# A change to a kernel

A Trainium2 kernel in Tile. Each change is traced through the code before it is run; then its result is given, and at the end why.

## The inputs

From the reference program:

~~~python
D_MODEL = 2048
BATCH = 1
SEQ = 256
DEPTH = 2
DEC_BATCH = 1
DEC_SEQ = 32
PAST_LEN = 256
CHUNK = 64
Q_BLOCK = 128
N_MIXERS = 2
N_RG = (DEPTH + 1) // 2
N_ATTN = DEPTH // 2
D_RNN = D_MODEL
RG_BLOCKS = 16
RG_BLK = D_RNN // RG_BLOCKS
RG_CONV_W = 4
RG_C = 8.0
N_HEADS = 8
HEAD_DIM = D_MODEL // (2 * N_HEADS)
D_ATT = 2 * N_HEADS * HEAD_DIM
D_FF = 5632
FFN_CONV_W = 3
EPS = 1e-6
NEG_INF = -1e30
kernel_name = "hybrid_rglru_diffattn_convffn_stream_step"
_drawn_inputs = setup_inputs
def setup_inputs(seed: int = 0) -> dict:
    key = jax.random.key(seed)
    ks = jax.random.split(key, 32)
    f32 = jnp.float32
    nrm = lambda k, shape, s: jax.random.normal(k, shape, f32) * s
    u_lam = jax.random.uniform(ks[13], (N_RG, D_RNN), f32, minval=0.9, maxval=0.999)
    return {
        "x_prompt": nrm(ks[0], (BATCH, SEQ, D_MODEL), 1.0),
        "x_sample": nrm(ks[1], (DEC_BATCH, DEC_SEQ, D_MODEL), 1.0),
        "state_rglru_conv": nrm(ks[2], (N_RG, DEC_BATCH, RG_CONV_W - 1, D_RNN), 1.0),
        "state_rglru_h": nrm(ks[3], (N_RG, DEC_BATCH, D_RNN), 0.5),
        "cache_attn_k": nrm(ks[4], (N_ATTN, DEC_BATCH, PAST_LEN, 2 * N_HEADS, HEAD_DIM), 1.0),
        "cache_attn_v": nrm(ks[5], (N_ATTN, DEC_BATCH, PAST_LEN, N_HEADS, 2 * HEAD_DIM), 1.0),
        "state_ffn_conv": nrm(ks[6], (DEPTH, DEC_BATCH, FFN_CONV_W - 1, 2 * D_FF), 1.0),
        "rg_norm": 1.0 + nrm(ks[7], (N_RG, D_MODEL), 0.02),
        "rg_w_in": nrm(ks[8], (N_RG, D_MODEL, 2 * D_RNN), D_MODEL ** -0.5),
        "rg_conv_w": nrm(ks[9], (N_RG, RG_CONV_W, D_RNN), RG_CONV_W ** -0.5),
        "rg_conv_b": nrm(ks[10], (N_RG, D_RNN), 0.01),
        "rg_gate_w": nrm(ks[11], (N_RG, RG_BLOCKS, RG_BLK, 2 * RG_BLK), RG_BLK ** -0.5),
        "rg_gate_b": nrm(ks[12], (N_RG, RG_BLOCKS, 2 * RG_BLK), 0.01),
        "rg_log_lambda": jnp.log(u_lam) - jnp.log1p(-u_lam),
        "rg_w_out": nrm(ks[14], (N_RG, D_RNN, D_MODEL), D_RNN ** -0.5),
        "at_norm": 1.0 + nrm(ks[15], (N_ATTN, D_MODEL), 0.02),
        "at_w_qkv": nrm(ks[16], (N_ATTN, D_MODEL, 3 * D_ATT), D_MODEL ** -0.5),
        "at_lambda": nrm(ks[17], (N_ATTN, 4, HEAD_DIM), 0.1),
        "at_subln": 1.0 + nrm(ks[18], (N_ATTN, 2 * HEAD_DIM), 0.02),
        "at_w_out": nrm(ks[19], (N_ATTN, D_ATT, D_MODEL), D_ATT ** -0.5),
        "ffn_norm": 1.0 + nrm(ks[20], (DEPTH, D_MODEL), 0.02),
        "ffn_w_up": nrm(ks[21], (DEPTH, D_MODEL, 2 * D_FF), D_MODEL ** -0.5),
        "ffn_conv_w": nrm(ks[22], (DEPTH, FFN_CONV_W, 2 * D_FF), FFN_CONV_W ** -0.5),
        "ffn_conv_b": nrm(ks[23], (DEPTH, 2 * D_FF), 0.01),
        "ffn_w_down": nrm(ks[24], (DEPTH, D_FF, D_MODEL), D_FF ** -0.5),
        "final_norm": 1.0 + nrm(ks[25], (D_MODEL,), 0.02),
    }
def setup_inputs(seed=0):
    import zlib
    import numpy as np
    out = dict(_drawn_inputs(seed))
    spreads = {}
    factors = {'rg_gate_b': 8.0,
     'at_norm': 2.732,
     'at_subln': 5.736,
     'ffn_conv_b': 4.666,
     'final_norm': 2.722}
    for name, (base, spread) in spreads.items():
        noise = np.random.default_rng([zlib.crc32(name.encode()), seed]).standard_normal(out[name].shape)
        drawn = base * np.exp(spread * noise) if base else spread * noise
        out[name] = __import__('jax').numpy.asarray(drawn.astype(out[name].dtype))
    for name, factor in factors.items():
        out[name] = (out[name] * factor).astype(out[name].dtype)
    return out
~~~

## The kernel

This version passes the check below. Parts that the changes do not touch are left out, as marked.

~~~python
import math
from contextlib import ExitStack
import numpy as np
import concourse.bacc as bacc
import concourse.bass as bass
import concourse.tile as tile
from concourse import bass_utils, mybir
from concourse.masks import make_identity
F32 = mybir.dt.float32
F32R = mybir.dt.float32r
I32 = mybir.dt.int32
AF = mybir.ActivationFunctionType
OP = mybir.AluOpType
AX = mybir.AxisListType
P = 128
D = 2048
NS, NP = 32, 256
T = NS + NP
KC = D // P
DFF = 5632
NF = DFF // P
HALF = NF // 2
NH = 8
EPS = 1e-6
NEG = -1e30
LAM0 = 0.8 - 0.6 * math.exp(-0.3 * 1)
SCALE = 128.0 ** -0.5
REC_W = 296
REC_N = 292
REC_P = 36
UP_W = 292
UP_N = 290
UP_P = 34
RG_COLS = {}
FF_COLS = {}
def _cols(table, parts):
    off = 0
    for name, n in parts:
        table[name] = (off, n)
        off += n
    return off
N_RG = _cols(RG_COLS, [("cw", 4 * KC), ("cb", KC), ("gb", 2 * KC), ("ll", KC),
                       ("h0", KC), ("hist", 3 * KC), ("an", KC), ("sub", 2), ("fin", KC)])
N_FF = _cols(FF_COLS, [("n0", KC), ("n1", KC)]
             + [(f"{k}{l}", n * 2 * NF) for l in range(2) for k, n in (("w", 3), ("b", 1), ("h", 2))])
class Stream:
    def __init__(self):
        self.units = []
        self.pending = []
        self.done = set()
        self.seq = 0
    def at(self, due, fn):
        self.pending.append((due, self.seq, fn))
        self.seq += 1
    def chain(self, base, *stages):
        if stages:
            lag, fn = stages[0]
            def run():
                fn()
                self.chain(base, *stages[1:])
            self.at(base + lag, run)
    def run_due(self, now):
        while True:
            ready = [e for e in self.pending if e[0] <= now]
            if not ready:
                return
            e = min(ready, key=lambda a: (a[0], a[1]))
            self.pending.remove(e)
            e[2]()
    def force(self, keys):
        while any(k not in self.done for k in keys):
            e = min(self.pending, key=lambda a: (a[0], a[1]))
            self.pending.remove(e)
            e[2]()
def trunk(ctx, tc, d, prefetch=5, ahead=3):
    nc = tc.nc
    S = Stream()
    const = ctx.enter_context(tc.tile_pool(name="const", bufs=1))
    main = ctx.enter_context(tc.tile_pool(name="main", bufs=1))
    wpool = ctx.enter_context(tc.tile_pool(name="wpool", bufs=4))
    com = ctx.enter_context(tc.tile_pool(name="com", bufs=2))
    pacc = ctx.enter_context(tc.tile_pool(name="pacc", bufs=4, space=bass.MemoryType.PSUM))
    psS = ctx.enter_context(tc.tile_pool(name="psS", bufs=1, space=bass.MemoryType.PSUM))
    psA = ctx.enter_context(tc.tile_pool(name="psA", bufs=2, space=bass.MemoryType.PSUM))
    x0 = main.tile([P, KC + 2 * T], F32, tag="x0", name="x0")
    xx = [x0[:, KC:]] + [main.tile([P, 2 * T], F32, tag=f"x{c}", name=f"x{c}") for c in range(1, KC // 2)]
    x = [xx[c // 2][:, (c % 2) * T:(c % 2 + 1) * T] for c in range(KC)]
    xh = [main.tile([P, T], F32R, tag=f"xh{c}", name=f"xh{c}") for c in range(KC)]
    xl = [main.tile([P, T], F32R, tag=f"xl{c}", name=f"xl{c}") for c in range(KC)]
    Hh = [main.tile([P, T], F32R, tag=f"Hh{c}", name=f"Hh{c}") for c in range(KC)]
    Hl = [main.tile([P, T], F32R, tag=f"Hl{c}", name=f"Hl{c}") for c in range(KC)]
    crg = const.tile([P, N_RG], F32, tag="crg", name="crg")
    cff = const.tile([P, N_FF], F32, tag="cff", name="cff")
    ones = const.tile([P, P], F32, tag="ones", name="ones")
    ones_r = const.tile([P, P], F32R, tag="ones_r", name="ones_r")
    ident = const.tile([P, P], F32, tag="ident", name="ident")
    lam = const.tile([P, 4], F32, tag="lam", name="lam")
    spc = const.tile([P, 5, KC], F32, tag="spc", name="spc")
    subc = const.tile([P, 2], F32, tag="subc", name="subc")
    st_conv = const.tile([P, KC, 2, 3], F32, tag="st_conv", name="st_conv")
    st_h = const.tile([P, KC, 2], F32, tag="st_h", name="st_h")
    st_ff = const.tile([P, 2 * NF, 2, 2], F32, tag="st_ff", name="st_ff")
    def rg(name, i, n=1):
        o = RG_COLS[name][0] + i
        return crg[:, o:o + n]
    def ff(name, i, n=1):
        o = FF_COLS[name][0] + i
        return cff[:, o:o + n]
    def r32(t):
        return t.bitcast(F32)
    def split(hi, lo, src):
        nc.scalar.activation(hi, src, AF.Copy)
        nc.vector.tensor_sub(lo, src, r32(hi))
    def norm_hi(c, gcol):
        nc.scalar.activation(xh[c], x[c], AF.Copy, scale=gcol)
    def norm_lo(c, gcol, key):
        nc.vector.scalar_tensor_tensor(xl[c], x[c], gcol, r32(xh[c]), op0=OP.mult, op1=OP.subtract)
        S.done.add((key, c))
    acc_box = {}
    nvz = com.tile([P, 2 * T], F32, tag="nvz", name="nvz", bufs=1)
    srb = com.tile([P, 2 * T], F32, tag="srb", name="srb", bufs=1)
    def first_sq(c):
        t = rgp.tile([P, 2 * T], F32, tag="ssw", name="ssw", bufs=1) if c == 0 else (nvz, srb)[c % 2]
        nc.scalar.activation(t, xx[c], AF.Square)
        if c == 0:
            acc_box["w"], acc_box["a"], acc_box["b"] = t, t[:, 0:T], t[:, T:2 * T]
        else:
            nc.vector.tensor_add(acc_box["w"], acc_box["w"], t)
    def norm_sq(c):
        sq = com.tile([P, T], F32, tag="sq", name="sq", bufs=4)
        nc.scalar.activation(sq, x[c], AF.Square)
        if c == 0:
            acc_box["a"] = srb[:, 0:T]
            nc.gpsimd.tensor_copy(acc_box["a"], sq)
        elif c == KC - 1:
            acc_box["b"] = sq
        else:
            nc.gpsimd.tensor_add(acc_box["a"], acc_box["a"], sq)
    def rsqrt_steps(total, n, tag):
        y = srb[:, T:] if tag == "rb" else com.tile([P, T], F32, tag=tag, name=tag, bufs=1)
        v, z, y = (t[:, :total.shape[-1]] for t in (nvz, nvz[:, T:], y))
        def guess():
            nc.vector.tensor_scalar(v, total, 1.0 / n, EPS, op0=OP.mult, op1=OP.add)
            nc.vector.tensor_scalar(y.bitcast(I32), v.bitcast(I32), -0.5, float(0x5F3759DF),
                                    op0=OP.mult, op1=OP.add)
        def cubic():
            nc.vector.tensor_mul(z, y, y)
            nc.vector.tensor_mul(z, z, v)
            nc.vector.scalar_tensor_tensor(z, z, -10.0 / 3.0, z, op0=OP.add, op1=OP.mult)
            nc.vector.scalar_tensor_tensor(y, z, 5.0, y, op0=OP.add, op1=OP.mult)
        def newton():
            nc.vector.tensor_mul(z, y, y)
            nc.vector.scalar_tensor_tensor(z, z, -0.5 * (3.0 / 8.0) ** 3, v, op0=OP.mult, op1=OP.mult)
            nc.vector.scalar_tensor_tensor(y, z, 1.5 * 3.0 / 8.0, y, op0=OP.add, op1=OP.mult)
        return y, guess, cubic, newton
    rb_box = {}
    def split_squares(total):
        hi, lo = (com.tile([P, T], F32R, tag="sq", name="sqs", bufs=4) for _ in range(2))
        split(hi, lo, total)
        return hi, lo
    def sum_squares(ps, parts):
        for z, part in enumerate(parts):
            nc.tensor.matmul(ps[:, :T], ones_r, part, start=z == 0, stop=z == 1)
    def norm_sum():
        nc.vector.tensor_add(acc_box["a"], acc_box["a"], acc_box["b"])
        acc_box["s"] = split_squares(acc_box["a"])
    BLOCKS = (0, P, T - P)
    def token_sums(o, *parts):
        for b, t in enumerate(BLOCKS):
            for z, part in enumerate(parts):
                nc.tensor.matmul(o[:, b:b + 1], part[:, t:t + P], ones[:, 0:1], start=z == 0,
                                 stop=z == len(parts) - 1)
        return o[:, 0:3]
    def first_root():
        o = psA.tile([P, 512], F32, tag="A", name="ssq_ps")
        rb_box["t"], *steps = rsqrt_steps(token_sums(o, acc_box["a"], acc_box["b"]), D, "ro")
        for f in steps:
            f()
    def first_row():
        ps = psS.tile([P, 2, 512], F32, tag="S", name="rb_ps")[:, 0, :T]
        for b, t in enumerate(BLOCKS):
            nc.tensor.transpose(ps[:, t:t + P], rb_box["t"][:, b:b + 1].broadcast_to([P, P]), ident)
        rb_box["r"] = srb[:, T:]
        nc.scalar.activation(rb_box["r"], ps, AF.Copy)
        S.done.add(("n0", "r"))
    def norm_row(key):
        ps = psA.tile([P, 512], F32, tag="A", name="ssq_ps")
        if "s" in acc_box:
            sum_squares(ps, acc_box.pop("s"))
        else:
            nc.tensor.matmul(ps[:, :T], ones, acc_box["a"], start=True, stop=False)
            nc.tensor.matmul(ps[:, :T], ones, acc_box["b"], start=False, stop=True)
        rb_box["r"], *steps = rsqrt_steps(ps[:, :T], D, "rb")
        for f in steps:
            f()
        S.done.add((key, "r"))
    def last_sums(part):
        return token_sums(psA.tile([P, 512], F32, tag="A", name="fin_ps"), part)
    def last_head():
        v = acc_box["v"] = srb[:, 0:3]
        nc.vector.tensor_scalar(v, last_sums(acc_box["a"]), 1.0 / D, EPS, op0=OP.mult, op1=OP.add)
        nc.scalar.activation(srb[:, T:T + 1], ones[:, 0:1], AF.Sqrt)
    def last_row():
        v, r, z = acc_box["v"], srb[:, T:T + 3], srb[:, T + 4:T + 7]
        nc.vector.scalar_tensor_tensor(v, last_sums(acc_box["b"]), 1.0 / D, v, op0=OP.mult, op1=OP.add)
        nc.scalar.activation(r, v, AF.Sqrt)
        nc.vector.reciprocal(r, r)
        nc.vector.tensor_mul(z, r, r)
        nc.vector.scalar_tensor_tensor(z, z, -0.5, v, op0=OP.mult, op1=OP.mult)
        nc.vector.scalar_tensor_tensor(r, z, 1.5, r, op0=OP.add, op1=OP.mult)
        ps = psS.tile([P, 2, 512], F32, tag="S", name="rb_ps")[:, 0, :T]
        for b, t in enumerate(BLOCKS):
            nc.tensor.transpose(ps[:, t:t + P], r[:, b:b + 1].broadcast_to([P, P]), ident)
        rb_box["ps"] = ps
    def evac_scaled(dst, ps, key):
        S.force([(key, "r")])
        nc.vector.tensor_mul(dst, ps, rb_box["r"][:, :ps.shape[-1]])
    def tile_units(src, m, k0, cuts, hi, lo, need, done, bank=None):
        st = {"ps": None, "bank": bank}
        out = []
        n = sum(cuts)
        a = 0
        for w in cuts:
            ks = list(range(a, a + w))
            out.append(dict(src=src[m, :, (k0 + a) * P:(k0 + a + w) * P], ks=ks, hi=hi, lo=lo, st=st,
                            first=a == 0, last=a + w == n, need=[need(k) for k in ks], done=done,
                            pre=None, mid=None))
            a += w
        return out
    def phase(tiles, group):
        out = []
        head, rest = tiles[:group], tiles[group:]
        for i in range(max(len(t) for t in head)):
            for t in head:
                if i < len(t):
                    out.append(t[i])
        for t in rest:
            out += t
        S.units += out
        return out
    def residual_done(m, gcol, key, final, late=0):
        def done(i, ps):
            def s1():
                nc.vector.tensor_add(x[m], x[m], ps[:, :T])
                if final is None:
                    return
                if final:
                    norm_sq(m)
                    nc.scalar.activation(x[m], x[m], AF.Copy, scale=gcol)
                    S.done.add((key, m))
                    return
                if late == 0:
                    s2()
                else:
                    S.at(i + 1 + late, s2)
            def s2():
                norm_hi(m, gcol)
                norm_sq(m)
                S.at(i + 2 + late, lambda: norm_lo(m, gcol, key))
            S.at(i + 1, s1)
            if final and m == KC - 2:
                S.at(i + 2, last_head)
            if final and m == KC - 1:
                S.at(i + 3, last_row)
            elif final is not None and m == KC - 1:
                S.at(i + 2, norm_sum)
                S.at(i + 3, lambda: norm_row(key))
        return done
    rgp_cm = tc.tile_pool(name="rgp", bufs=2)
    rgp = rgp_cm.__enter__()
    pools = {"rg": (rgp_cm, rgp)}
    recbuf = [rgp.tile([P, REC_W], F32, tag=f"rec{i}", name=f"rec{i}", bufs=1) for i in range(2)]
    lamb = rgp.tile([P, 4, P], F32, tag="lamb", name="lamb", bufs=1)
    rgs = {}
    gws = {}
    def gate_weights_load(n):
        raw = rgp.tile([P, 256], F32, tag="gwr", name="gwr")
        nc.sync.dma_start(raw, d["w_gate"][n])
        gws[n] = raw
    def gate_weights_split(n):
        hi = rgp.tile([P, 256], F32R, tag="gwh", name="gwh")
        lo = rgp.tile([P, 256], F32R, tag="gwl", name="gwl")
        split(hi, lo, gws[n])
        gws[n] = (hi, lo)
    def rec_done(n):
        def done(i, ps):
            buf = recbuf[n % 2]
            e = rgs[n] = {}
            k = n % 2
            if n < 2:
                gate_weights_load(n)
            def s1():
                if n >= 2:
                    gate_weights_load(n)
                nc.gpsimd.tensor_copy(buf[:, 0:3], rg("hist", 3 * n, 3))
                S.force([("n0", "r")])
                rb = rb_box["r"]
                nc.vector.tensor_mul(buf[:, 3:35], ps[:, 0:NS], rb[:, 0:NS])
                nc.vector.tensor_mul(buf[:, 39:295], ps[:, NS:T], rb[:, NS:T])
                e["xc"] = rgp.tile([P, REC_N], F32, tag="xc", name="xc", bufs=4)
                nc.scalar.activation(e["xc"], buf[:, 0:REC_N], AF.Identity,
                                     scale=rg("cw", n), bias=rg("cb", n))
                nc.gpsimd.tensor_copy(st_conv[:, n, 0, :], buf[:, 292:295])
                nc.gpsimd.tensor_copy(st_conv[:, n, 1, :], buf[:, 32:35])
            def s2():
                for t in range(1, 4):
                    nc.vector.scalar_tensor_tensor(e["xc"], buf[:, t:t + REC_N], rg("cw", t * KC + n),
                                                   e["xc"], op0=OP.mult, op1=OP.add)
            def s3():
                e["h"] = rgp.tile([P, REC_N], F32R, tag="xch", name="xch")
                nc.scalar.activation(e["h"], e["xc"], AF.Copy)
                gate_weights_split(n)
            def s4():
                e["l"] = rgp.tile([P, REC_N], F32R, tag="xcl", name="xcl")
                nc.vector.tensor_sub(e["l"], e["xc"], r32(e["h"]))
            def s6():
                if k == 0:
                    gp = psS.tile([P, 2, 512], F32, tag="S", name="gate_ps")
                    e["gp"] = [gp[:, j, :REC_N] for j in range(2)]
                else:
                    e["gp"] = [psA.tile([P, 512], F32, tag="A", name="gate_ps")[:, :REC_N] for j in range(2)]
# ... lines 322 to 328 left out
            def s7():
                gp = e["gp"]
                r = rgp.tile([P, REC_N], F32, tag="r", name="r", bufs=2)
                e["i"] = rgp.tile([P, REC_N], F32, tag="ip", name="ip", bufs=4)
                nc.scalar.activation(r, gp[0], AF.Sigmoid, bias=rg("gb", 2 * n))
                nc.scalar.activation(e["i"], gp[1], AF.Sigmoid, bias=rg("gb", 2 * n + 1))
                e["t"] = rgp.tile([P, REC_N], F32, tag="t", name="t", bufs=4)
                nc.scalar.activation(e["t"], r, AF.Tanh, scale=spc[:, 0, n:n + 1])
                e["q"] = rgp.tile([P, REC_N], F32, tag="q", name="q", bufs=2)
                nc.scalar.activation(e["q"], e["t"], AF.Copy, bias=1.0)
                nc.gpsimd.tensor_mul(e["i"], e["i"], e["xc"])
            def s8():
                nc.vector.reciprocal(e["q"], e["q"])
                nc.gpsimd.tensor_mul(e["i"], e["i"], e["q"])
            def s9():
                e["a"] = rgp.tile([P, REC_N], F32, tag="a", name="a", bufs=4)
                nc.scalar.activation(e["a"], e["q"], AF.Copy, scale=2.0, bias=-1.0)
            w = (-1, 1, 1, 1)[n] if n < 4 else 0
            stages = [(1, s1), (1, s2), (1 + n, s3), (2 + n, s4)] if n < 2 else \
                     [(1, s1), (2, s2), (3, s3), (4, s4)]
            stages += [(t + w, f) for t, f in ((6, s6), (7, s7), (8, s8), (9, s9))]
            if k == 1:
                def s10():
                    for q in (n - 1, n):
                        u = rgs[q]
                        nc.scalar.activation(u["t"], u["t"], AF.Sqrt, scale=4.0)
                        nc.gpsimd.tensor_mul(u["i"], u["i"], u["t"])
                def s11(q):
                    def f():
                        u = rgs[q]
                        u["hs"] = rgp.tile([P, T], F32, tag="hs", name="hs", bufs=4)
                        nc.vector.tensor_tensor_scan(u["hs"][:, 0:NS], u["a"][:, 0:NS], u["i"][:, 0:NS],
                                                     rg("h0", q), op0=OP.mult, op1=OP.add)
                        nc.vector.tensor_tensor_scan(u["hs"][:, NS:T], u["a"][:, REC_P:REC_N],
                                                     u["i"][:, REC_P:REC_N], 0.0,
                                                     op0=OP.mult, op1=OP.add)
                        nc.gpsimd.tensor_copy(st_h[:, q, :], u["hs"][:, NS - 1:T:NP])
                        S.done.add(("hs", q))
                    return f
                stages += [(10 + w, s10), (11 + w, s11(n - 1)), (12 + w, s11(n))]
            S.chain(15 if n < 2 else i, *stages)
        return done
    def gate_done(n):
        def done(i, ps):
            e = {}
            k = n % 2
            def s1():
                e["y"] = rgp.tile([P, T], F32, tag="y", name="y", bufs=4)
                evac_scaled(e["y"], ps[:, :T], "n0")
            def s2():
                nc.scalar.activation(e["y"], e["y"], AF.Gelu_apprx_tanh)
            def s3():
                nc.gpsimd.tensor_mul(e["y"], e["y"], rgs[n]["hs"])
            def s4():
                nc.scalar.activation(Hh[n], e["y"], AF.Copy)
            def s5():
                nc.vector.tensor_sub(Hl[n], e["y"], r32(Hh[n]))
                S.done.add(("H0", n))
            w = 0 if k else 2
            S.at(max(i + 1, 17), s1)
            S.at(i + 2 + w, s2)
            due = [i + 3 + w]
            def poll():
                if ("hs", n) in S.done:
                    s3()
                    S.chain(due[0], (1, s4), (2, s5))
                else:
                    due[0] += 1
                    S.at(due[0], poll)
            S.at(due[0], poll)
        return done
    ffx = {}
    def up_done(l, half, j, branch, pair):
        def done(i, ps):
            f = branch * NF + half * HALF + j
            key = f"n{2 * l + 1}"
            def s1():
                buf = pair.setdefault(("buf", branch), ffx["buf"][ffx["n"] % 3])
                ffx["n"] += 1
                nc.gpsimd.tensor_copy(buf[:, 0:2], ff(f"h{l}", 2 * f, 2))
                S.force([(key, "r")])
                rb = rb_box["r"]
                nc.vector.tensor_mul(buf[:, 2:34], ps[:, 0:NS], rb[:, 0:NS])
                nc.vector.tensor_mul(buf[:, 36:292], ps[:, NS:T], rb[:, NS:T])
                c = pair[branch] = ffx["pool"].tile([P, UP_N], F32, tag=f"c{branch}", name="c")
                nc.scalar.activation(c, buf[:, 0:UP_N], AF.Identity,
                                     scale=ff(f"w{l}", f), bias=ff(f"b{l}", f))
                nc.gpsimd.tensor_copy(st_ff[:, f, 0, :], buf[:, 290:292])
                nc.gpsimd.tensor_copy(st_ff[:, f, 1, :], buf[:, 32:34])
            def s2():
                c, buf = pair[branch], pair[("buf", branch)]
                for t in range(1, 3):
                    nc.vector.scalar_tensor_tensor(c, buf[:, t:t + UP_N], ff(f"w{l}", t * 2 * NF + f), c,
                                                   op0=OP.mult, op1=OP.add)
            def s3():
                nc.scalar.activation(pair[0], pair[0], AF.Gelu_apprx_tanh)
            def s3b():
                h = pair["h"] = ffx["pool"].tile([P, T], F32, tag="h", name="h")
                g, u = pair[0], pair[1]
                nc.vector.tensor_mul(h[:, 0:NS], g[:, 0:NS], u[:, 0:NS])
                nc.vector.tensor_mul(h[:, NS:T], g[:, UP_P:UP_N], u[:, UP_P:UP_N])
                nc.scalar.activation(ffx["h"][j], h, AF.Copy)
            def s4():
                nc.vector.tensor_sub(ffx["l"][j], pair["h"], r32(ffx["h"][j]))
                S.done.add((("up", l, half), j))
            if branch == 0:
                S.chain(i, (1, s1), (2, s2), (3, s3))
            else:
                S.chain(i, (1, s1), (2, s2), (3, s3b), (4, s4))
        return done
    at = {}
    def head_cache_load(h):
        p = at["pool"]
        kr = p.tile([P, 2, NP], F32, tag="kr", name="kr", bufs=1)
        vr = p.tile([P, 2, NP], F32, tag="vr", name="vr", bufs=1)
        nc.sync.dma_start(kr, d["cache_k"][h])
        nc.sync.dma_start(vr, d["cache_v"][h])
        at[("cr", h)] = (kr, vr)
    def head_cache_split(h, nm):
        p = at["pool"]
        if nm == "v":
            cv = at[("cv", h)] = p.tile([P, 2, 2, NP], F32R, tag="cv", name="cv", bufs=1)
            split(cv[:, :, 0, :], cv[:, :, 1, :], at[("cr", h)][1])
            return
        hi = p.tile([P, 2, T], F32R, tag="ckh", name="ch", bufs=1)
        lo = p.tile([P, 2, T], F32R, tag="ckl", name="cl", bufs=1)
        split(hi[:, :, 0:NP], lo[:, :, 0:NP], at[("cr", h)][0])
        at[("ck", h)] = (hi, lo)
    def qk_done(h, which, j):
        def done(i, ps):
            e = {}
            def s1():
                if which == "q" and j == 0:
                    head_cache_load(h)
                p = at["pool"]
                e["f"] = p.tile([P, T], F32, tag="qkf", name="qkf", bufs=3)
                evac_scaled(e["f"], ps[:, :T], "n2")
                e["w"] = p.tile([P, 2, T], F32R, tag=f"{which}{j}", name="qk", bufs=1)
                e["h"], e["l"] = e["w"][:, 0], e["w"][:, 1]
                nc.scalar.activation(e["h"], e["f"], AF.Copy)
            def s2():
                nc.vector.tensor_sub(e["l"], e["f"], r32(e["h"]))
                at[(which, h, j)] = e["w"]
                if which == "q":
                    qs = at["qs"][:, j]
                    nc.scalar.activation(qs[:, 0:NS], e["f"][:, 0:NS], AF.Copy)
                    nc.vector.tensor_sub(qs[:, NS:2 * NS], e["f"][:, 0:NS], r32(qs)[:, 0:NS])
                if which == "k":
                    ckh, ckl = at[("ck", h)]
                    nc.scalar.activation(ckh[:, j, NP:T], e["f"][:, 0:NS], AF.Copy)
                    nc.vector.tensor_sub(ckl[:, j, NP:T], e["f"][:, 0:NS], r32(ckh)[:, j, NP:T])
                if which == "q" and j == 1:
                    head_cache_split(h, "k")
            S.chain(i, (1, s1), (2, s2))
            if which == "k":
                S.at(i + 3, lambda: nc.sync.dma_start(d["o_k"][2 * h + j], e["f"]))
                if j == 1:
                    lags = (5, 6, 8, 11, 12) if h < NH - 1 else (4, 5, 6, 8, 9)
                    S.chain(i, *[(t, lambda f=f: f(h)) for t, f in
                                 zip(lags, (scores, scores_softmax, combine, probs_t, probs_lo))])
                    S.at(i + 3, lambda: head_cache_split(h, "v"))
        return done
    def mm3(o, a, b, start=True, stop=True):
        (ah, al), (bh, bl) = a, b
        nc.tensor.matmul(o, ah, bh, start=start, stop=False)
        nc.tensor.matmul(o, ah, bl, start=False, stop=False)
        nc.tensor.matmul(o, al, bh, start=False, stop=stop)
    def cut(pair, *sl):
        return tuple(t[sl] for t in pair)
    def scores(h):
        sp = psS.tile([P, 2, 512], F32, tag="S", name="sc_ps")
# ... lines 500 to 502 left out
        for j in range(2):
# ... lines 504 to 506 left out
            mm3(sp[:, j, 256:512], (q[:, 0, Q1], q[:, 1, Q1]), (k[:, 0, KEYS], k[:, 1, KEYS]))
            ss = psA.tile([P, 512], F32, tag="A", name="ss_ps")
            for z, ck in enumerate(at[("ck", h)]):
                nc.tensor.matmul(ss[:, 0:T], at["qs"][:, j], ck[:, j], start=z == 0, stop=z == 1)
            at[("ss", h)].append(ss)
    def scores_add(h):
        p = at["pool"]
        sp = at[("sp", h)]
        nc.vector.tensor_copy(at["half"], sp[:, :, 128:256])
        nc.vector.tensor_add(sp[:, :, 0:128], sp[:, :, 0:128], at["half"])
        nc.vector.memset(sp[0:64, :, 64:128], NEG)
        nc.vector.memset(sp[0:64, :, 448:512], NEG)
        sss = at["sss"]
        for j, ss in enumerate(at[("ss", h)]):
            nc.scalar.activation(sss[:, j], ss[NS:2 * NS, 0:T], AF.Copy)
            nc.vector.tensor_add(sss[:, j], sss[:, j], ss[0:NS, 0:T])
    PARTS = ((0, 128, 0, 128), (128, 384, 256, 512))
    def softmax(h):
        p = at["pool"]
        sp, sss = at[("sp", h)], at["sss"]
        mx = p.tile([P, 6], F32, tag="mx", name="mx")
        sm = p.tile([P, 6], F32, tag="sm", name="sm")
        mxs = p.tile([P, 2], F32, tag="mxs", name="mxs")
        sms = p.tile([P, 2], F32, tag="sms", name="sms")
        nc.vector.tensor_reduce(mx[:, 0:2], sp[:, :, 0:128], axis=AX.X, op=OP.max)
        nc.vector.tensor_reduce(mx[:, 2:4], sp[:, :, 256:512], axis=AX.X, op=OP.max)
        nc.vector.tensor_scalar(mx[:, 0:4], mx[:, 0:4], -SCALE, None, op0=OP.mult)
        nc.vector.tensor_reduce(mxs[0:NS], sss, axis=AX.X, op=OP.max)
        nc.vector.tensor_scalar(mxs[0:NS], mxs[0:NS], -SCALE, None, op0=OP.mult)
        pp = p.tile([P, 2, 384], F32, tag="pp", name="pp", bufs=1)
        for b, (lo, hi, a, e) in enumerate(PARTS):
            for j in range(2):
                c = 2 * b + j
                nc.scalar.activation(pp[:, j, lo:hi], sp[:, j, a:e], AF.Exp, scale=SCALE,
                                     bias=mx[:, c:c + 1], accum_out=sm[:, c:c + 1])
        for j in range(2):
            nc.scalar.activation(sss[:, j], sss[:, j], AF.Exp, scale=SCALE,
                                 bias=mxs[0:NS, j:j + 1], accum_out=sms[0:NS, j:j + 1])
        at[("p", h)] = (pp, sm, sms)
    def scores_softmax(h):
        scores_add(h)
        softmax(h)
    def combine(h):
        pp, sm, sms = at[("p", h)]
        sss, pps = at["sss"], at["pps"]
        nc.vector.reciprocal(sm[:, 0:4], sm[:, 0:4])
        nc.vector.reciprocal(sms[0:NS], sms[0:NS])
        for c in (1, 3):
            nc.vector.tensor_scalar(sm[:, c:c + 1], sm[:, c:c + 1], lam[:, 3:4], None, op0=OP.mult)
        nc.vector.tensor_scalar(sms[0:NS, 1:2], sms[0:NS, 1:2], lam[0:NS, 3:4], None, op0=OP.mult)
        for b, (lo, hi) in enumerate(((0, 128), (128, 384))):
            nc.vector.tensor_scalar(pp[:, 0, lo:hi], pp[:, 0, lo:hi], sm[:, 2 * b:2 * b + 1], None,
                                    op0=OP.mult)
            nc.vector.scalar_tensor_tensor(pp[:, 0, lo:hi], pp[:, 1, lo:hi], sm[:, 2 * b + 1:2 * b + 2],
                                           pp[:, 0, lo:hi], op0=OP.mult, op1=OP.add)
        nc.vector.tensor_scalar(sss[:, 0], sss[:, 0], sms[0:NS, 0:1], None, op0=OP.mult)
        for b in range(3):
            c = slice(128 * b, min(128 * b + 128, T))
            nc.vector.scalar_tensor_tensor(pps[NS * b:NS * b + NS, 0:c.stop - c.start], sss[:, 1, c],
                                           sms[0:NS, 1:2], sss[:, 0, c], op0=OP.mult, op1=OP.add)
    def probs_t(h):
        p = at["pool"]
        pp, pps = at[("p", h)][0], at["pps"]
        tp = psA.tile([P, 512], F32, tag="A", name="pt_ps")
        ts = psA.tile([P, 512], F32, tag="A", name="pts_ps")
        nc.tensor.transpose(ts[:, 0:128], pps, ident)
        for b in range(3):
            nc.tensor.transpose(tp[:, 128 * b:128 * b + 128], pp[:, 0, 128 * b:128 * b + 128], ident)
        pt = p.tile([P, 2, 384], F32R, tag="pt", name="pt", bufs=1)
        hi, lo = pt[:, 0], pt[:, 1]
        sm = at["pts"]
        three = ts[:, 0:96].rearrange("p (b t) -> p b t", b=3)
        nc.scalar.activation(sm[:, 1:4, 1, :], three, AF.Copy)
        nc.scalar.activation(hi, tp[:, 0:384], AF.Copy)
        at[("pt", h)] = (pt, sm, three, tp)
    def probs_lo(h):
        pt, sm, three, tp = at[("pt", h)]
        nc.vector.tensor_sub(pt[:, 1], tp[:, 0:384], r32(pt)[:, 0])
        nc.vector.tensor_sub(sm[:, 1:4, 0, :], three, r32(sm)[:, 1:4, 1, :])
        S.done.add(("pt", h))
    def v_done(h, e_):
        def done(i, ps):
            def s1():
                f = at["pool"].tile([P, T], F32, tag="vf", name="vf")
                evac_scaled(f, ps[:, :T], "n2")
                at[("vf", h, e_)] = f
            def s2():
                p = at["pool"]
                if h < NH - 1:
                    tp = psS.tile([P, 2, 512], F32, tag="S", name="vt_ps")
                    tp, ts = tp[:, 0, :], tp[:, 1, :]
                else:
                    tp, ts = (psA.tile([P, 512], F32, tag="A", name="vt_ps") for _ in range(2))
                for z in range(2):
                    f = at[("vf", h, z)]
                    nc.tensor.transpose(tp[:, 128 * z:128 * z + 128], f[:, 32:160], ident)
                    nc.tensor.transpose(tp[:, 256 + 128 * z:384 + 128 * z], f[:, 160:288], ident)
                    nc.tensor.transpose(ts[:, 128 * z:128 * z + 128], f[:, 0:128], ident)
                vh, vl = (p.tile([P, 512], F32R, tag="vp" + z, name="vp", bufs=1) for z in "hl")
                vs = at["vs"]
                nc.scalar.activation(vh, tp, AF.Copy)
                nc.scalar.activation(vs[0:NS, 0:256], ts[0:NS, 0:256], AF.Copy)
                nc.vector.tensor_sub(vl, tp, r32(vh))
                nc.vector.tensor_sub(vs[0:NS, 256:512], ts[0:NS, 0:256], r32(vs)[0:NS, 0:256])
                at[("v", h)] = (vh, vl)
            S.at(i + 1, s1)
            S.at(i + 3, lambda: nc.sync.dma_start(d["o_v"][2 * h + e_], at[("vf", h, e_)]))
            if e_ == 1:
                if h < NH - 1:
                    S.chain(i, (4, s2), (9, lambda: av(h)), (10, lambda: osq_split(h)),
                            (11, lambda: subln(h, i + 11)))
                else:
                    S.chain(i, (2, s2), (6, lambda: av(h)), (7, lambda: subln(h, i + 7)))
        return done
    def av(h):
        S.force([("pt", h)])
        p = at["pool"]
        pt, sm = at[("pt", h)][:2]
        cv = at[("cv", h)]
        al = slice(None)
        at[("o", h)] = []
        sqs = []
        if h < NH - 1:
            sp = psS.tile([P, 2, 512], F32, tag="S", name="os_ps")[:, 0, :]
        else:
            sp = psA.tile([P, 512], F32, tag="A", name="os_ps")
        for b in range(3):
            w = sm[:, b:b + 2].rearrange("p b z t -> p (b z t)")
            m = at["vs"] if b == 2 else cv[:, b].rearrange("p z e -> p (z e)")
            nc.tensor.matmul(sp, w, m, start=b == 0, stop=b == 2)
        half = at["osh"]
# ... lines 638 to 640 left out
        for e_ in range(2):
            o = psA.tile([P, 512], F32, tag="A", name="o_ps")
            v0 = cut(at[("v", h)], al, slice(128 * e_, 128 * e_ + 128))
            v1 = cut(at[("v", h)], al, slice(256 + 128 * e_, 384 + 128 * e_))
            mm3(o[:, 128:384], v0, (pt[:, 0, 0:256], pt[:, 1, 0:256]), stop=False)
            mm3(o[:, 256:384], v1, (pt[:, 0, 256:384], pt[:, 1, 256:384]), start=False)
            os_ps.append(o)
        for e_ in range(2):
            o = os_ps[e_]
            nc.tensor.transpose(o[:, 0:P], half[:, 128 * e_:128 * e_ + 128], ident)
            os_ = p.tile([P, T], F32, tag="os", name="os")
# ... lines 652 to 654 left out
        for e_ in range(2):
            sq = p.tile([P, T], F32, tag="osq", name="osq")
            nc.scalar.activation(sq, at[("o", h)][e_], AF.Square)
            sqs.append(sq)
        nc.gpsimd.tensor_add(sqs[0], sqs[0], sqs[1])
        at[("osq", h)] = sqs[0]
    def osq_split(h):
        at[("osq", h)] = split_squares(at[("osq", h)])
    def subln(h, now):
        ps = psA.tile([P, 512], F32, tag="A", name="osq_ps")
        if h < NH - 1:
            sum_squares(ps, at[("osq", h)])
        else:
            nc.tensor.matmul(ps[:, :T], ones, at[("osq", h)], start=True, stop=True)
        r, *steps = rsqrt_steps(ps[:, :T], 256, "ro")
        def out():
            for e_ in range(2):
                nc.vector.scalar_tensor_tensor(at[("o", h)][e_], at[("o", h)][e_], subc[:, e_:e_ + 1], r,
                                               op0=OP.mult, op1=OP.mult)
                nc.scalar.activation(Hh[2 * h + e_], at[("o", h)][e_], AF.Copy)
        def out_lo():
            for e_ in range(2):
                c = 2 * h + e_
                nc.vector.tensor_sub(Hl[c], at[("o", h)][e_], r32(Hh[c]))
                S.done.add(("H1", c))
        steps += [out, out_lo]
        steps[0]()
        lags = (1, 2, 4, 5) if h < NH - 1 else (1, 2, 3, 4)
        S.chain(now, *zip(lags, steps[1:]))
    def need_of(key):
        return lambda k: (key, k)
    order = [("r", 0), ("r", 1), ("g", 0), ("g", 1), ("r", 2), ("r", 3)]
    for n in range(4, KC, 2):
        order += [("r", n), ("r", n + 1), ("g", n - 2), ("g", n - 1)]
    order += [("g", KC - 2), ("g", KC - 1)]
    tiles = [tile_units(d["w_in"], n + (KC if w == "r" else 0), 0, [8, 8] if n >= 2 else [2, 2, 4, 8],
                        xh, xl, need_of("n0"), rec_done(n) if w == "r" else gate_done(n))
             for w, n in order]
    phase(tiles, 4)
    def open_pool(name, old):
        def f():
            if old:
                cm = pools.pop(old)[0]
                cm.__exit__(None, None, None)
            cm = tc.tile_pool(name=name, bufs=2)
            pools[name] = (cm, cm.__enter__())
        return f
    phase([tile_units(d["w_rg_out"], m, 0, [8, 8], Hh, Hl, need_of("H0"),
                      residual_done(m, ff("n0", m), "n1", False)) for m in range(KC)], 4)
    def ffn(l, nkey_next, gnext, final, old):
        name = f"ffn{l}"
        def begin():
            open_pool(name, old)()
            p = pools[name][1]
            ffx["pool"] = p
            ffx["n"] = 0
            ffx["h"] = Hh + [p.tile([P, T], F32R, tag=f"Hh{c}", name="Hhx", bufs=1) for c in range(KC, HALF)]
            ffx["l"] = Hl + [p.tile([P, T], F32R, tag=f"Hl{c}", name="Hlx", bufs=1) for c in range(KC, HALF)]
            ffx["buf"] = [p.tile([P, UP_W], F32, tag=f"up{c}", name=f"up{c}", bufs=1) for c in range(3)]
            for b in ffx["buf"]:
                nc.gpsimd.memset(b[:, 34:36], 0.0)
        for half in range(2):
            tiles = []
            for j in range(HALF):
                pair = {}
                for br in range(2):
                    m = br * NF + half * HALF + j
                    tiles.append(tile_units(d[f"w_up{l}"], m, 0, [8, 8], xh, xl, need_of(f"n{2 * l + 1}"),
                                            up_done(l, half, j, br, pair)))
            us = phase(tiles, 4 if half == 0 else 1)
            if half == 0:
                us[0]["pre"] = begin
# ... lines 727 to 730 left out
    class LazyList:
        def __init__(self, box, key):
            self.box, self.key = box, key
        def __getitem__(self, i):
            return self.box[self.key][i]
    ffn(0, "n2", lambda m: rg("an", m), False, "rg")
    def attn_begin():
# ... lines 738 to 740 left out
        for name, shape, dt, part in (("pts", [P, 4, 2, NS], F32R, lambda t: r32(t)[:, 0]),
# ... lines 742 to 745 left out
            at[name] = at["pool"].tile(shape, dt, tag=name, name=name, bufs=1)
            nc.gpsimd.memset(part(at[name]), 0.0)
        at["sss"] = at["pool"].tile([NS, 2, T], F32, tag="sss", name="sss", bufs=1)
        at["half"] = at["pool"].tile([P, 2, P], F32, tag="half", name="half", bufs=1)
    tiles = []
# ... lines 751 to 755 left out
        for e_ in range(2):
# ... lines 757 to 768 left out
    units = S.units
    def load(u, raw=None):
        n = len(u["ks"]) * P
        u["raw"] = raw or wpool.tile([P, 1024], F32, tag="wr", name="wr", bufs=4)
        nc.sync.dma_start(u["raw"][:, :n], u["src"])
    def cut_hi(u):
        n = len(u["ks"]) * P
        u["wh"] = wpool.tile([P, 1024], F32R, tag="wh", name="wh")
        nc.scalar.activation(u["wh"][:, :n], u["raw"][:, :n], AF.Copy)
    def cut_lo(u):
        n = len(u["ks"]) * P
        u["wl"] = wpool.tile([P, 1024], F32R, tag="wl", name="wl")
        nc.vector.tensor_sub(u["wl"][:, :n], u["raw"][:, :n], r32(u["wh"])[:, :n])
    def cutw(u):
        cut_hi(u)
        cut_lo(u)
# ... lines 785 to 788 left out
    def load_x(eng, *pairs):
        for c in pairs:
            eng.dma_start(xx[c], d["x"][c - 1])
    def split_x(a, b):
        for c in range(a, b):
            norm_hi(c, x0[:, c:c + 1])
            norm_lo(c, x0[:, c:c + 1], "n0")
    def coef():
        l = rg("ll", 0, KC)
        o, e, s, s2, q = (spc[:, i, :] for i in range(5))
        nc.scalar.activation(e, l, AF.Abs)
        nc.scalar.activation(e, e, AF.Exp, scale=-1.0)
        nc.gpsimd.tensor_scalar(s, e, 2.0, None, op0=OP.add)
        nc.vector.reciprocal(s, s)
        nc.gpsimd.tensor_mul(s, s, e)
        nc.gpsimd.tensor_mul(s2, s, s)
        nc.gpsimd.memset(q, 1.0 / 17)
        for k in range(7, -1, -1):
            nc.gpsimd.tensor_mul(q, q, s2)
            nc.gpsimd.tensor_scalar(q, q, 1.0 / (2 * k + 1), None, op0=OP.add)
        nc.gpsimd.tensor_mul(q, q, s)
        nc.gpsimd.tensor_scalar(q, q, 8.0, None, op0=OP.mult)
        nc.gpsimd.tensor_scalar(o, l, -4.0, 0.0, op0=OP.mult, op1=OP.max)
        nc.gpsimd.tensor_add(o, o, q)
    warm = psA.tile([P, 512], F32, tag="A", name="warm")
    for _ in range(8):
        nc.tensor.matmul(warm[:, 0:P], ones, ones, start=True, stop=True)
    raws = [rgp.tile([P, T], F32, tag="hs" if i < 4 else "y", name="w0", bufs=4) for i in range(8)]
    raws += [None, cff[:, 0:512], cff[:, 512:1024], lamb.rearrange("p a b -> p (a b)")]
    nc.scalar.dma_start(x0[:, :KC + T], d["x0"][:, :KC + T])
    nc.scalar.dma_start(x0[:, KC + T:], d["x0"][:, KC + T:])
    for i in range(15):
        load(units[i], raws[i] if i < 12 else None)
        for pair in {3: (1,), 7: (2,), 9: (3,), 11: (4,), 12: (5, 6, 7)}.get(i, ()):
            load_x(nc.sync, pair)
        if i == 12:
            nc.sync.dma_start(crg, d["p_rg"])
    make_identity(nc, ident)
    cutw(units[0])
    split_x(0, 2)
    for u in units[1:4]:
        cutw(u)
    def side_loads():
        nc.sync.dma_start(cff, d["p_ff"])
        nc.sync.dma_start(lamb, d["p_lam"].partition_broadcast(P))
    def lam_setup():
        pr = lamb[:, 0:4:2, :]
        nc.vector.tensor_mul(pr, lamb[:, 0:4:2, :], lamb[:, 1:4:2, :])
        nc.vector.tensor_reduce(lam[:, 0:2], pr, axis=AX.X, op=OP.add)
        nc.scalar.activation(lam[:, 0:2], lam[:, 0:2], AF.Exp)
        nc.vector.tensor_sub(lam[:, 2:3], lam[:, 1:2], lam[:, 0:1])
        nc.vector.tensor_scalar(lam[:, 3:4], lam[:, 2:3], -LAM0, None, op0=OP.add)
        nc.vector.tensor_scalar(subc, rg("sub", 0, 2), 1.0 - LAM0, None, op0=OP.mult)
    for t, c in ((1, 2), (3, 4), (5, 6), (8, 8)):
        S.at(t, lambda c=c: split_x(c, c + 2))
    sq = lambda *cs: [lambda c=c: first_sq(c) for c in cs]
    after = {9: [lambda: split_x(10, KC)], 10: sq(0, 1, 2, 3), 11: sq(4, 5), 12: sq(6, 7)}
    S.at(13, coef)
    S.at(15, first_root)
    units[15]["mid"] = (6, first_row)
    S.at(24, side_loads)
    S.at(40, lam_setup)
    def rg_states():
        nc.scalar.dma_start(d["o_conv"], st_conv.rearrange("p c s r -> p (c s r)"))
        nc.scalar.dma_start(d["o_h"], st_h.rearrange("p c s -> p (c s)"))
    S.at(72 + 14, rg_states)
    spare = {}
    dma_ptr, cut_ptr, lows = 15, 4, []
    for i, u in enumerate(units):
        while dma_ptr < len(units) and dma_ptr <= i + prefetch:
            load(units[dma_ptr])
            dma_ptr += 1
        cuts = units[cut_ptr:i + ahead + 1]
        cut_ptr += len(cuts)
        for c in cuts:
            cut_hi(c)
        S.run_due(i)
        lows += cuts
        while lows and i != 14:
            cut_lo(lows.pop(0))
        for f in after.get(i, ()):
            f()
        if u["pre"]:
            u["pre"]()
        S.force(u["need"])
        if u["first"]:
            bank = u["st"]["bank"]
            if bank is None:
                u["st"]["ps"] = pacc.tile([P, 512], F32, tag="acc", name="acc")
            else:
                if bank == 0:
                    spare["ps"] = psS.tile([P, 2, 512], F32, tag="S", name="spare")
                u["st"]["ps"] = spare["ps"][:, bank, :]
        ps = u["st"]["ps"]
        nk = len(u["ks"])
        for z, k in enumerate(u["ks"]):
            if u["mid"] and z == u["mid"][0]:
                u["mid"][1]()
            o = ps[:, :T]
            wh, wl = u["wh"][:, z * P:(z + 1) * P], u["wl"][:, z * P:(z + 1) * P]
            h, lo = u["hi"][k], u["lo"][k]
            nc.tensor.matmul(o, wh, h, start=u["first"] and z == 0, stop=False)
            nc.tensor.matmul(o, wh, lo, start=False, stop=False)
            nc.tensor.matmul(o, wl, h, start=False, stop=u["last"] and z == nk - 1)
        if u["last"]:
            u["done"](i, ps)
    S.run_due(10 ** 9)
    rb = rb_box["ps"]
    for c in range(2):
# ... lines 898 to 903 left out
    for cm, _ in list(pools.values())[::-1]:
        cm.__exit__(None, None, None)
def build(arrays, outs):
    nc = bacc.Bacc("TRN2", target_bir_lowering=False, num_devices=1)
    d = {}
    for k, a in arrays.items():
        d[k] = nc.dram_tensor(k, a.shape, mybir.dt.from_np(a.dtype), kind="ExternalInput").ap()
    for k, s in outs.items():
        d[k] = nc.dram_tensor(k, s, F32, kind="ExternalOutput").ap()
    with tile.TileContext(nc) as tc, ExitStack() as ctx:
        with tc.manual_schedule():
            trunk(ctx, tc, d)
    nc.finalize()
    return nc
def vec(a):
    a = a.reshape(-1, a.shape[-1] // P, P)
    return a.transpose(2, 0, 1).reshape(P, -1)
def rows(a):
    a = a.reshape(a.shape[0], -1, P)
    return a.transpose(2, 1, 0).reshape(P, -1)
def weight(a):
    k, m = a.shape
    return np.ascontiguousarray(
        a.reshape(k // P, P, m // P, P).transpose(2, 1, 0, 3)).reshape(m // P, P, k)
# ... lines 928 to 978 left out
~~~

## The check

Each version is built for the chip and then run in the instruction-level simulator with its race detector on. The run must end, and the outputs must be finite and agree with the reference within bounds. A version can fail by a data race, a semaphore race, a deadlock, NaN or inf, wrong values, a read of memory that it has not written, or a refusal by the build. The simulator fills memory that was never written with NaN and refuses most reads of bytes that still belong to an earlier tile. Tile gives a tile its slot at its first write; tiles of one tag take their slots in the order in which the code first writes them, while other ready work may be reordered; a deadlock over slots is found when the kernel is built. The race detector takes semaphore waits and drains, with what follows from them, as order. Queue order serves between TensorE's matmuls and transposes, except in the row-tile case below; on another engine it does not order a compute instruction's write after an earlier compute instruction's read, whatever the distance. It also counts as data races, when nothing orders them, two engines on one PSUM bank and 32-partition quadrant, reads included; two matmuls from different row tiles of one tiling mode into one bank and quadrant; and two Pool instructions in which different Q7 cores both read or both write the same 16 partitions, the cores being counted from each operand's start partition. A wait on an engine's compute instruction covers its earlier compute instructions. Most reads of SBUF or PSUM bytes last written under another tensor's name are refused, padding included.

## Change 1, to the kernel above

~~~diff
--- before.py
+++ after.py
@@ -343,7 +343,7 @@
             def s9():
                 e["a"] = rgp.tile([P, REC_N], F32, tag="a", name="a", bufs=4)
                 nc.scalar.activation(e["a"], e["q"], AF.Copy, scale=2.0, bias=-1.0)
-            w = (-1, 1, 1, 1)[n] if n < 4 else 0
+            w = (-1, 1, 2, 1)[n] if n < 4 else 0
             stages = [(1, s1), (1, s2), (1 + n, s3), (2 + n, s4)] if n < 2 else \
                      [(1, s1), (2, s2), (3, s3), (4, s4)]
             stages += [(t + w, f) for t, f in ((6, s6), (7, s7), (8, s8), (9, s9))]
@@ -366,7 +366,7 @@
                         S.done.add(("hs", q))
                     return f
                 stages += [(10 + w, s10), (11 + w, s11(n - 1)), (12 + w, s11(n))]
-            S.chain(15 if n < 2 else i, *stages)
+            S.chain(16 if n < 2 else i, *stages)
         return done
     def gate_done(n):
         def done(i, ps):
@@ -385,9 +385,10 @@
                 nc.vector.tensor_sub(Hl[n], e["y"], r32(Hh[n]))
                 S.done.add(("H0", n))
             w = 0 if k else 2
-            S.at(max(i + 1, 17), s1)
-            S.at(i + 2 + w, s2)
-            due = [i + 3 + w]
+            first = max(i + 1, 18)
+            S.at(first, s1)
+            S.at(max(i + 2 + w, first), s2)
+            due = [max(i + 3 + w, first + 1)]
             def poll():
                 if ("hs", n) in S.done:
                     s3()
@@ -688,7 +689,8 @@
         order += [("r", n), ("r", n + 1), ("g", n - 2), ("g", n - 1)]
     order += [("g", KC - 2), ("g", KC - 1)]
     tiles = [tile_units(d["w_in"], n + (KC if w == "r" else 0), 0, [8, 8] if n >= 2 else [2, 2, 4, 8],
-                        xh, xl, need_of("n0"), rec_done(n) if w == "r" else gate_done(n))
+                        xh, xl, need_of("n0"), rec_done(n) if w == "r" else gate_done(n),
+                        "A" if (w, n) == ("r", 2) else None)
              for w, n in order]
     phase(tiles, 4)
     def open_pool(name, old):
@@ -844,8 +846,8 @@
     sq = lambda *cs: [lambda c=c: first_sq(c) for c in cs]
     after = {9: [lambda: split_x(10, KC)], 10: sq(0, 1, 2, 3), 11: sq(4, 5), 12: sq(6, 7)}
     S.at(13, coef)
-    S.at(15, first_root)
-    units[15]["mid"] = (6, first_row)
+    units[15]["mid"] = (3, first_root)
+    units[16]["mid"] = (2, first_row)
     S.at(24, side_loads)
     S.at(40, lam_setup)
     def rg_states():
@@ -864,7 +866,7 @@
             cut_hi(c)
         S.run_due(i)
         lows += cuts
-        while lows and i != 14:
+        while lows and i not in (14, 15):
             cut_lo(lows.pop(0))
         for f in after.get(i, ()):
             f()
@@ -873,7 +875,9 @@
         S.force(u["need"])
         if u["first"]:
             bank = u["st"]["bank"]
-            if bank is None:
+            if bank == "A":
+                u["st"]["ps"] = psA.tile([P, 512], F32, tag="A", name="acc_a")
+            elif bank is None:
                 u["st"]["ps"] = pacc.tile([P, 512], F32, tag="acc", name="acc")
             else:
                 if bank == 0:
~~~

### Trace

**Step 1. The hunks.**
- `w = (-1, 1, 2, 1)[n]`: the late stages of recurrence tile 2 (s6 to s9) come one unit later. Tags first written there: S, r, ip, t, q, a.
- `S.chain(16 if n < 2 else i, ...)`: every stage of tiles 0 and 1 comes one unit later. Tags S, A, xc, xch, xcl, gwh, gwl, r, ip, t, q, a, hs.
- `gate_done`: g0 and g1 evacuate at 18 or later, with s2 and the poll clamped.
- The tile ("r", 2) accumulates in a psA "A" bank instead of pacc.
- `first_root` goes to z=3 of unit 15, `first_row` to z=2 of unit 16.
- `cut_lo` is held back at i=14 and i=15.
- The bank choice gains `"A"`.

**Step 2. Unit numbers.** The first four tiles are cut [2,2,4,8] and interleaved: units 0..15, with r0, r1, g0, g1 ending at 12, 13, 14, 15. Then r2 is 16-17, r3 18-19, r4 20-21, r5 22-23, g2 24-25, g3 26-27. Unit 15 has 8 ks and so does 16, so z=3 and z=2 both occur.

**Step 3. Is ("n0","r") set before its first force?** r0's s1 is due at 17, and `run_due(17)` comes after unit 16, in which `first_row` adds the key. `rb_box["t"]` is set in unit 15, before unit 16. acc_box is complete after i=12. Closed by the emission order.

**Step 4. PSUM.** r0, r1, g0, g1 fill pacc. r2 takes an A bank: A's order is warm, ssq_ps (unit 15), acc_a (16), two gate_ps for n=1. ssq_ps is read by `guess()` in the same call, and acc_a is read by r2's s1 at 18; n=1's s6 is at 16+7=23. r3 at unit 18 wants r0's pacc bank, read at 17; r4 at 20 wants r1's, read at 17; r5 at 22 and g2 at 24 want g0's and g1's, read at 18. psS: first_row at 16 with its ACT read at once, gate 0 at 21 read at 22, gate 2 at 25 read at 26, gate 4 at 27. No bank is wanted before its reads are issued.

**Step 5. gate_done.** g0 (i=14): s1 18, s2 max(18,18)=18, poll max(19,19)=19. g1 (i=15): s1 18, s2 max(17,18)=18, poll 19. In each, s1 has the lower seq and so goes first. A middle one, g2 (i=25): 26, 29, 30, as before.

**Step 6. The held cut_lo.** wr has 4 slots; the users are u8, u12, u13, u14, u15, u16, u17, ... u21, so u21 takes u17's slot. `load(units[21])` is written at the top of i=16, while `cut_lo(17)` now comes later in i=16. Can that block? The load sits on the sync queue; cut_lo(17) is VectorE work on u17's raw and wh, and needs no later load. It is a delay, not a cycle.

**Step 7. xch and xcl, two slots each.** Before, s6(0) was at 20 and s3(2) at 17+3=20, s6 going first by seq. Now s6(0) is at 21 and s3(2) still at 20: xch2's ACT write is issued ahead of the matmuls that free xch0. Those matmuls are on TensorE, behind unit 20, whose wh was cut at i=17. ACT stalls, TensorE proceeds, the slot comes free. The same inversion holds for xch3 (22 against s6(1) at 23) and xch4 (24 against s6(2) at 25). Unit 24's cut_hi was at i=21, ahead of the stalled write. Lines 322 to 328 are part of s6 and are left out, but these stalls cross engines, and the printed lines show no return path.

**Step 8. xc, four slots.** xc4 is written in s1(4) at 22; xc0's last read is in s7(0), 16+6=22. s7(0) was queued in run_due(21), s1(4) only by done(21) after that unit, so s7(0) goes first. xc5 against s7(1), both at 24: likewise s7(1) first.

**Step 9. The q tag, `bufs=2`.** `e["q"]` is first written in s7 by `nc.scalar.activation(e["q"], e["t"], AF.Copy, bias=1.0)`, and last read in s9 by `nc.scalar.activation(e["a"], e["q"], ...)`, both on ScalarE.
Times s7/s9: n=0 22/24, n=1 24/26, n=2 (base 17, w=2) 26/28, n=3 (base 19, w=1) 27/29, n=4 (base 21, w=0) 28/30.
q2 takes q0's slot (free after 24), q3 takes q1's (after 26). q4 at 28 needs q2's slot, free only after s9(2), also at 28. Which of the two goes first?
- s6(4) is queued when s4(4) runs, in run_due(25).
- s8(2) is queued when s7(2) runs, in run_due(26).
- At 27, s6(4) therefore precedes s8(2). It queues s7(4) for 28; then s8(2) queues s9(2) for 28.
- At 28, s7(4) has the lower seq and is emitted first.

So ScalarE's program has the write of q4 ahead of the read of q2 that must free the slot, and q3's slot frees only at 29. The kernel is built under `tc.manual_schedule()`, and the Trainium skill says ScalarE's queue is strict FIFO. Kept in written order, q4's write waits for s9(2), and s9(2) sits behind it on the same engine. With the old w of 1, s9(2) was at 27 and s7(4) at 28, so the old order was sound.

**Step 10. Could the schedule still escape?** s9(2) needs only q2 from `nc.vector.reciprocal` and an a slot, so it has no data dependence on q4. If other ready ScalarE work may be hoisted over a write blocked on a slot, s9(2) goes first and nothing hangs. Whether manual scheduling permits this is not fixed by the printed lines; the name points to written order.

**Step 11. ip, four slots.** ip4 in s7(4) at 28 needs ip0, last read by s11(0), 16+12=28, on VectorE. s11(0) is queued by s10 at 27, after s6(4) by seq, so it also follows s7(4). s11(0)'s inputs come from s10 at 27, before; this stall crosses engines and ends. t0 is last used in s10 at 27; hs4 at 34 needs hs0, read by g0's s3 around 29.

**Step 12. Values.** The arithmetic is unchanged: srb and nvz keep their producers, and the sums are the same. No unwritten byte is newly read.

**Step 13. Weighing.** The only same-engine inversion is q4 against s9(2); it depends on ScalarE keeping the written order. If kept, the slot wait closes on itself and is reported at build. No race or value fault competes with it. The forecast is a deadlock over the q slots, with a pass as the alternative if the builder hoists s9(2).

Verdict before the run: it deadlocks (chance of passing: 37 in 100).

### Result

The version deadlocked.

~~~text
DeadlockException: Deadlock detected!
Tile q_1197 (needed by I-1198, InstActivation from kernel.py::338) is waiting for a slot of tag 'q' (without tag= or offset=, a tile's tag is its name) of pool 'rgp' (bufs=2); all of that tag's slots are held by q_1093, q_1150.
Tile wr_1345 (needed by I-1346, InstDMACopy from kernel.py::775) is waiting for a slot of tag 'wr' (without tag= or offset=, a tile's tag is its name) of pool 'wpool' (bufs=4); all of that tag's slots are held by wr_1133, wr_1187, wr_1238, wr_1288.
If the tiles on a line above must be live at the same time, raise bufs= for their tag or give some of them another tag.
  line 966, in kernel: nc = build(a, outs)
  line 917, in build: with tile.TileContext(nc) as tc, ExitStack() as ctx:
~~~

## Trying a fix

Step 9 found this fault. `q_1197` is q4, whose write is I-1198 at line 338; `q_1093` and `q_1150` are q2 and q3. `s9(2)` sits behind that write on ScalarE. `wr_1345` is a weight load stalled downstream. Restoring the 1 for n=2 suffices, without enlarging the tag.

~~~diff
--- before.py
+++ after.py
@@ -344,5 +344,5 @@
                 e["a"] = rgp.tile([P, REC_N], F32, tag="a", name="a", bufs=4)
                 nc.scalar.activation(e["a"], e["q"], AF.Copy, scale=2.0, bias=-1.0)
-            w = (-1, 1, 2, 1)[n] if n < 4 else 0
+            w = (-1, 1, 1, 1)[n] if n < 4 else 0
             stages = [(1, s1), (1, s2), (1 + n, s3), (2 + n, s4)] if n < 2 else \
                      [(1, s1), (2, s2), (3, s3), (4, s4)]
~~~

Tile 2 now runs s6 to s9 at 24 to 27, so `s9(2)` precedes `s7(4)` at 28; q2 at 25 still follows `s9(0)` at 24. Gate 2 takes psS at 24, after gate 0 is read at 22. xch4 now follows `s6(2)`. The ip4 write still precedes `s11(0)` at 28, but that stall crosses to VectorE and ends. The xch2, xch3 and matching gate-weight stalls remain, with producers already issued; left-out lines are the main risk. No space is added. Chance of passing: 86 in 100.

The patched version passed the check.

The run confirms that the one-number patch passes; the patched version was not run on a chip. It cures the fault for the check and adds no buffer. It gives up only the extra unit for `s6` to `s9` of tile 2; every other hunk of the change stays, though no run tested one alone. A third `q` slot might also serve, but its space was not tested.

## Why change 1 failed

The rule: under `tc.manual_schedule()`, a first write that needs a slot must not be emitted ahead of the read that frees it on the same in-order engine. It comes from the order in which `run_due` takes equal due times, by sequence number, and from the result, in which the write was not passed by the read. Before the change `s9(2)` was due at 27, one unit ahead of `s7(4)`.

On a chip. The build stops while the instructions are being ordered, so no program exists and nothing reaches a chip.

On a chip. The build stops while the instructions are being ordered, so no program exists and nothing reaches a chip.

The trace in hindsight. Step 9 decided it: both due times and the sequence-number tie at 28 recount correctly. Step 10 left open whether ready ScalarE work could be hoisted over the blocked write under `tc.manual_schedule()`; the result shows that it was not here. Step 7 rested partly on the left-out lines of `s6`. The patched version still has its stalls on xch2 and xch3, and it passes, which agrees with the reading that those stalls end; the one on xch4 is gone with the patch. Step 6 called the late `cut_lo` a mere delay; the patched version keeps that hold and passes, which bears it out.

To carry over. When one tile's stages are shifted in a due-time queue, recompute for each tag with few slots whether the last read of the old tile is still emitted before the first write that reuses its slot, breaking equal due times by sequence number, above all where both sit on one engine.
